# A change to a kernel

A Trainium2 kernel in raw Bass. Each change is traced through the code before it is run; then its result is given, and at the end why.

## The inputs

From the reference program:

~~~python
D_MODEL = 2048
BATCH = 1
SEQ = 256
DEPTH = 1
N_MEM = 256
MLA_HEADS = 16
QK_NOPE_DIM = 128
QK_ROPE_DIM = 64
V_HEAD_DIM = 128
KV_LORA_RANK = 512
QK_HEAD_DIM = QK_NOPE_DIM + QK_ROPE_DIM
SOFTMAX_SCALE = QK_HEAD_DIM ** -0.5
ROPE_THETA = 10000.0
Q_BLOCK = 128
LRU_WIDTH = D_MODEL
LRU_BLOCKS = 16
LRU_BLOCK_DIM = LRU_WIDTH // LRU_BLOCKS
LRU_CONV_WIDTH = 4
LRU_C = 8.0
X_HEADS = 4
X_HEAD_DIM = 128
D_FF = 5632
FFN_CONV_WIDTH = 3
EPS = 1e-6
Q_COLS = MLA_HEADS * QK_HEAD_DIM
IN_SIZES = (Q_COLS, KV_LORA_RANK, QK_ROPE_DIM, LRU_WIDTH, LRU_WIDTH, D_MODEL, D_MODEL)
IN_COLS = sum(IN_SIZES)
IN_SPLIT_IDX = tuple(int(v) for v in np.cumsum(IN_SIZES)[:-1])
kernel_name = "hybrid_mla_rglru_gated_merge_layer"
~~~

The reference program's inputs, by name, type and shape:

~~~text
x: float32 [1, 256, 2048]
mem: float32 [1, 256, 2048]
positions: int32 [1, 256]
g_pre_mix: float32 [1, 2048]
g_post_mix: float32 [1, 2048]
w_in: float32 [1, 2048, 11840]
g_ckv: float32 [1, 512]
w_ukv: float32 [1, 512, 4096]
w_o_mla: float32 [1, 2048, 2048]
w_conv_lru: float32 [1, 4, 2048]
b_conv_lru: float32 [1, 2048]
w_rg: float32 [1, 16, 128, 128]
b_rg: float32 [1, 16, 128]
w_ig: float32 [1, 16, 128, 128]
b_ig: float32 [1, 16, 128]
lru_lambda: float32 [1, 2048]
w_o_lru: float32 [1, 2048, 2048]
w_out: float32 [1, 2048, 2048]
g_pre_x: float32 [1, 2048]
g_post_x: float32 [1, 2048]
g_mem: float32 [1, 2048]
w_cq: float32 [1, 2048, 512]
w_ck: float32 [1, 2048, 512]
w_cv: float32 [1, 2048, 512]
w_co: float32 [1, 512, 2048]
g_pre_ffn: float32 [1, 2048]
g_post_ffn: float32 [1, 2048]
w_up: float32 [1, 2048, 11264]
w_fconv: float32 [1, 3, 11264]
b_fconv: float32 [1, 11264]
w_down: float32 [1, 5632, 2048]
~~~

## The kernel

This version passes the check below. Parts that the changes do not touch are left out, as marked.

~~~python
from contextlib import ExitStack
import concourse.bass as bass
from concourse import mybir
F32 = mybir.dt.float32
F32R = mybir.dt.float32r
I32 = mybir.dt.int32
ALU = mybir.AluOpType
ACT = mybir.ActivationFunctionType
AX = mybir.AxisListType.X
P = 128
D = 2048
T = 256
KT = D // P
# ... lines 14 to 21 left out
EPS = 1e-6
SLOTS = 4
LEAD = 2
OFF_CKV = HEADS * QH
OFF_LX = OFF_CKV + RANK + ROPE
OFF_LY = OFF_LX + D
OFF_GM = OFF_LY + D
OFF_GL = OFF_GM + D
X_GROUPS = [(0, 1), (1, 1), (2, 2), (4, 4), (8, 4), (12, 4)]
X_GROUP = [n for n, (_, count) in enumerate(X_GROUPS) for _ in range(count)]
CKV_BANKS = [3, 7]
# ... lines 33 to 39 stand in the diff
SCALE = QH ** -0.5
TERMS = [(0, 0), (1, 0), (0, 1)]
XSCALE = 128 ** -0.5
Q_ORDER = [1, 2, 0]
NEG = -1e30
G_PRE_MIX, G_POST_MIX, G_PRE_X, G_POST_X, G_MEM, G_PRE_FFN, G_POST_FFN, B_CONV = range(0, 128, 16)
W_CONV, B_RG, B_IG, LAM, G_CKV = 128, 192, 208, 224, 240
W_F, B_F = 256, 640
class Phase:
    def __init__(self, after, trips, ends, crosses=True):
# ... lines 50 to 54 left out
        self.used, self.done, g = [], [], 0
        for e in ends:
            self.done += [g + j + 1 for j in range(e)]
# ... lines 58 to 75 left out
class Tally:
    def __init__(self, eng, sem):
        self.eng, self.sem, self.n, self.off = eng, sem, 0, 0
    def mark(self, ins):
        ins.then_inc(self.sem, 1)
        self.n += 1
        return ins
    def now(self):
        return self.off + self.n
    def wait(self):
        self.eng.wait_ge(self.sem, self.now())
    def link(self, ins):
        self.mark(ins)
        self.wait()
# ... lines 90 to 108 left out
def build(nc, a, out):
# ... lines 110 to 120 left out
    with ExitStack() as ctx:
        def sb(name, shape, dt=F32):
            return ctx.enter_context(nc.sbuf_tensor(name, shape, dt))
        def sem(name):
            return ctx.enter_context(nc.semaphore(name))
        raw = sb("raw", [P, SLOTS, 2048])
        wsp = sb("wsp", [P, SLOTS, 2, 2048], F32R)
        hsp = sb("hsp", [P, KT, 2 * T], F32R)
        asp = sb("asp", [P, KT, 2 * T], F32R)
        big_a = sb("big_a", [P, KT, T])
        big_b = sb("big_b", [P, KT, T])
        scr = sb("scr", [P, 4096])
        cr = sb("cr", [P, 4, T])
        par = sb("par", [P, 6 * P])
        ident = sb("ident", [P, P])
        ones = sb("ones", [P, P])
        mask = sb("mask", [P, 3 * P])
        pos_i = sb("pos_i", [P, T], I32)
# ... lines 139 to 144 stand in the diff
            return scr[:, c * T:(c + n) * T]
        a_tok = big_a[:, :, :].rearrange("p (m k) t -> p m (k t)", m=2)
        b_tok = big_b[:, :, :].rearrange("p (m k) t -> p m (k t)", m=2)
        out_sb = raw[:, 0:2, :]
        x3_tok, y_tok = a_tok, b_tok
        g_row, sq_junk = raw[:, 2, :], raw[:, 3, :]
        yg = scr[:, :].rearrange("p (m d) -> p m d", m=2)
        ckv_tok = scr[:, 0:4 * T].rearrange("p (m d) -> p m d", m=2)
        ckv_junk = [s(8, 2), s(10, 2)]
        ckv_diag, x_diag = ([cur[:, n * P:(n + 1) * P] for n in at] for at in ((0, 1), (2, 3)))
# ... lines 155 to 171 left out
        junk, junk3 = ([scr[:, n * T:(n + 2) * T] for n in at] for at in ((0, 2), (12, 14)))
# ... lines 173 to 178 left out
        landed = [sem(f"landed{n}") for n in range(SLOTS)]
        hi_done, lo_done, gemm_step = sem("hi_done"), sem("lo_done"), sem("gemm_step")
        cross_done, tile_out = sem("cross_done"), sem("tile_out")
        dve_self, pool_self = sem("dve_self"), sem("pool_self")
        x_in = [sem(f"x_in{n}") for n in range(len(X_GROUPS))]
        x_rows_in = [sem(f"x_rows_in{m}") for m in range(2)]
        par_in, pos_in, gate_w_in, mem_in, x2_in = (
            sem(n) for n in ("par_in", "pos_in", "gate_w_in", "mem_in", "x2_in"))
        out_stored = sem("out_stored")
        consts_made, mask_made = sem("consts_made"), sem("mask_made")
        lam_exp, kv_cur = sem("lam_exp"), sem("kv_cur")
        g_in0, par_ready = sem("g_in0"), sem("par_ready")
        x_sq, x_hi, x_lo, x_diag_made, x_row_mm, x_row_out = (
            sem(n) for n in ("x_sq", "x_hi", "x_lo", "x_diag_made", "x_row_mm", "x_row_out"))
        first_in = [sem(f"first_in{c}") for c in range(2)]
        first_hi, first_lo = sem("first_hi"), sem("first_lo")
        h_scaled, h_hi, h_lo = sem("h_scaled"), sem("h_hi"), sem("h_lo")
        ckv_mm, ckv_sq, ckv_out, ckv_scaled, ckv_turned, ckv_hi, ckv_lo = (
            sem(n) for n in ("ckv_mm", "ckv_sq", "ckv_out", "ckv_scaled", "ckv_turned", "ckv_hi", "ckv_lo"))
        var_ready, root_ready = sem("var_ready"), sem("root_ready")
        angle_ready, table_ready = sem("angle_ready"), sem("table_ready")
        rot_done, roped = sem("rot_done"), sem("roped")
        scores_done, neg_max, exps_done, sums_inv, probs_ready, probs_turned, probs_copied, pv_done, o_hi, o_lo = (
            sem(n) for n in ("scores_done", "neg_max", "exps_done", "sums_inv", "probs_ready", "probs_turned",
                             "probs_copied", "pv_done", "o_hi", "o_lo"))
        conv_done, gates_mm, gates_act, lru_t, lru_root, lru_a, lru_scan, y_act, hrg, hrg_hi, hrg_lo = (
            sem(n) for n in ("conv_done", "gates_mm", "gates_act", "lru_t", "lru_root", "lru_a", "lru_scan",
                             "y_act", "hrg", "hrg_hi", "hrg_lo"))
        lru_rc = sem("lru_rc")
        merged_out, m_turned, m_hi, m_lo = sem("merged_out"), sem("m_turned"), sem("m_hi"), sem("m_lo")
        mem_sq, mem_cols_in, mem_hi, mem_lo, mem_diag_made, mem_row_mm, mem_row_out = (
            sem(n) for n in ("mem_sq", "mem_cols_in", "mem_hi", "mem_lo", "mem_diag_made", "mem_row_mm", "mem_row_out"))
        rms_ready = sem("rms_ready")
        g_mix_in, wo_mm, wo_sq, wo_gain = (sem(n) for n in ("g_mix_in", "wo_mm", "wo_sq", "wo_gain"))
# ... lines 213 to 219 stand in the diff
        dn_done, y_out, g_in = sem("dn_done"), sem("y_out"), sem("g_in")
        fin_sq, fin_out = sem("fin_sq"), sem("fin_out")
        def wo_ready(eng, n):
            if n % 4 == 3:
                eng.wait_ge(gemm_step, PH_WO.g0 + 8 * (n // 4 + 1))
            else:
                eng.wait_ge(wo_mm, 3 * (n // 4) + n % 4 + 1)
        def co_ready(eng, n):
# ... lines 228 to 231 left out
        def wo_cols(n):
            return n // 2 % 2, slice((n // 4) * 1024 + (n % 2) * 512, (n // 4) * 1024 + (n % 2 + 1) * 512)
        def quarter(b):
            return slice(b * 512, (b + 1) * 512)
# ... lines 236 to 239 left out
        def load_rows(eng, m):
            eng.dma_start(a_tok[:, m, :], x_tok[:, m, :]).then_inc(x_rows_in[m], 16)
# ... lines 242 to 244 left out
        def xst(h, n):
            at = 64 + 8 * h + 2 * n
            return st[:, at:at + 2]
        def col(base, m):
            return par[:, bass.ds(m + base, 1)]
        def piece_size(ph, i, c):
            if ph is PH_A:
                return 2 * (RANK + ROPE) if c < ph.n else 8 * QH
            if ph is PH_Q0 and c < ph.n:
                return 8 * QH
            last = isinstance(i, int) and i == ph.trips - 1
            if (ph is PH_Q and not (last and c >= ph.n)) or (ph is PH_UKV and last and c >= ph.n):
# ... lines 257 to 271 left out
        def _(sp):
            def piece(ph, i, c, k, cols, src):
# ... lines 274 to 276 left out
                dst = raw[:, slot, 0:k * cols].rearrange("p (k c) -> p k c", k=k)
# ... lines 278 to 345 left out
            for c in range(4):
                piece(PH_CO, 0, c, 1, D, w_co[:, c:c + 1, :])
# ... lines 348 to 357 left out
            sp.dma_start(g_row, a["g_post_ffn"].to_broadcast([P, D])).then_inc(g_in, 16)
            for m in range(2):
                for b in range(4):
                    sp.wait_ge(fin_out, 4 * m + b + 1)
                    cols = slice(b * 512, (b + 1) * 512)
                    sp.dma_start(out_tok[:, m, cols], out_sb[:, m, cols]).then_inc(out_stored, 16)
            sp.wait_ge(out_stored, 128)
        @block.tensor
        def _(pe):
# ... lines 367 to 445 left out
            def turn(src_tok, k, bank, col, done):
                for m in range(2):
                    mm = pe.transpose(ps[:, bank, col + m * P:col + (m + 1) * P], src_tok[:, m, k * P:(k + 1) * P], ident[:, :])
                mm.then_inc(done, 1)
# ... lines 450 to 491 left out
            def turn_ckv():
# ... lines 493 to 495 left out
                for j in range(RT):
                    for m in range(2):
                        at = (j % 2) * T + m * P
# ... lines 499 to 583 left out
            for i in range(PH_OM.trips):
                for c in range(8):
                    token_piece(PH_OM, i, c, asp, [0, 1, 2, 3])
# ... lines 587 to 609 left out
            def turn_merged(ks):
                for k in ks:
# ... lines 612 to 615 left out
                    turn(a_tok, k, 4 + k // 2 % 4, (k % 2) * T, m_turned)
            def o_lru(i):
                last = isinstance(i, int) and i == PH_OL.trips - 1
                for c in range(8):
                    if c == 4:
                        pe.wait_ge(hrg_lo, KT)
                    token_piece(PH_OL, i, c, hsp if c < 4 else asp, [0, 1, 2, 3])
# ... lines 623 to 628 left out
            for p in range(16):
# ... lines 630 to 633 left out
                for m, k in [(m, k) for m in range(2) for k in pair] if p == 0 else [(m, k) for k in pair for m in range(2)]:
                    if p == 0 and k == 0:
                        pe.wait_ge(tile_out, PH_OL.t_end - 2 + 2 * m)
                    for b in range(2):
                        at = (k % 2) * 1024 + b * 512
                        mm = rows_mm(4 * (p // 8) + 2 * m + b, hsp, k, m, p % 4, slice(at, at + 512), k == 0, k == KT - 1)
# ... lines 640 to 644 left out
            def turn_x2(c):
                for k in X2_TURNS[c]:
# ... lines 647 to 650 left out
                    turn(a_tok, k, 4 + k // 2 % 4, (k % 2) * T, x2_turned)
# ... lines 652 to 654 left out
            for u in range(2):
                wide_unit(PH_CK, 0, u, asp, between=turn_x2)
# ... lines 657 to 665 left out
            def x_turn(h):
                pe.wait_ge(probs_ready, 32 + 2 * (h + 1))
                for m in range(2):
                    for q in range(2):
                        mm = pe.transpose(ps[:, 4 + h, m * T + q * P:m * T + (q + 1) * P],
                                          XP[h][:, q, m * P:(m + 1) * P], ident[:, :])
# ... lines 672 to 680 left out
            for c in range(4):
                arrive(PH_CV, 0, c)
                u, h = c // 2, c % 2
                for m in range(2):
# ... lines 685 to 689 left out
                    for k in range(8):
                        f, l = h == 0 and k == 0, h == 1 and k == 7
                        token_tile(PH_CV, 2 * u + m, m, lambda _, two, k=k: rhs(k, two), 8 * h + k, 1, asp, f, l,
# ... lines 693 to 702 left out
            def co(c, m, bs=range(4)):
                arrive(PH_CO, 0, c)
                pe.wait_ge(o_lo, HEADS // 2 + (XH if m else c + 1))
                for b in bs:
                    if (c, m) == (0, 0) and b % 2 == 0:
                        pe.wait_ge(tile_out, PH_CV.t_end - 2 + b)
                    mm = rows_mm(4 * m + b, hsp, c, m, c, quarter(b), c == 0, c == 3)
                    if c == 3 and (m, b) != (1, 3):
                        mm.then_inc(co_mm, 1)
                if m and bs[-1] == 3:
# ... lines 713 to 726 stand in the diff
                for _ in range(count):
                    pe.matmul(ps[:, 1, 0:P], ident[:, :], ident[:, :], start=True, stop=True)
            co(0, 0)
            x_pv(2)
            x_pv(3)
            co(1, 0)
            co(0, 1)
            co(1, 1)
            for m in range(2):
                for b in range(4):
                    for c in (2, 3):
                        co(c, m, [b])
# ... lines 739 to 755 stand in the diff
                        for m in range(2):
                            mm = pe.matmul(ps[:, 4, m * P:(m + 1) * P], ones[:, :], diag[m], start=True, stop=True)
                        mm.then_inc(rr_mm, 1)
                    wide_unit(up, i, 0, asp, ready=x3_ready if first else None)
                    wide_piece(up, i, 2, asp)
                    if first:
                        rr_sum()
                    wide_piece(up, i, 3, asp)
# ... lines 764 to 769 left out
                def dn_mm(c, k, m, b, first, last):
                    return rows_mm(4 * m + b, hsp, k, m, c, quarter(b), first, last)
# ... lines 772 to 804 left out
        def _(act):
            act.dma_start(par[:, 0:KT], a["tables"][:, 0:KT]).then_inc(g_in0, 16)
            load_half(act, 0, 0)
            def root(n, out_, in_, scale=1.0):
                act.wait_ge(var_ready, n)
                act.activation(out_, in_, ACT.Sqrt, scale=scale).then_inc(root_ready, 1)
            def hi(ph, i, c):
# ... lines 812 to 816 left out
                elif not isinstance(i, int) or ph.g(i, 0) > 0:
# ... lines 818 to 820 left out
                act.activation(wsp[:, p0 % SLOTS, 0, 0:n], raw[:, p0 % SLOTS, 0:n], ACT.Copy).then_inc(hi_done, 1)
            def cross(ph, i, j, slot=None, bank=None, scaled=None, scale=1.0):
                slot = j % 4 if slot is None else slot
                bank = j % 4 if bank is None else bank
                act.wait_ge(gemm_step, ph.g(i, ph.done[j]))
                if not isinstance(i, int) or ph.t(i, j) >= 3:
                    act.wait_ge(tile_out, ph.t(i, j) - 2)
                if scaled is not None:
                    act.wait_ge(up_ready, scaled)
                act.activation(cr[:, slot, :], ps[:, bank, T:2 * T], ACT.Copy, scale=scale).then_inc(cross_done, 1)
            def gate(ph, i, j, bank, dst, scale=1.0):
                act.wait_ge(gemm_step, ph.g(i, ph.done[j]))
                act.wait_ge(tile_out, ph.t(i, j))
                act.activation(dst, ps[:, bank, :], ACT.Sigmoid, scale=scale).then_inc(tile_out, 1)
            act.wait_ge(consts_made, 1)
            act.activation(st[:, 95:96], ones[:, 0:1], ACT.Sqrt)
            def x_high(ks):
                for k in ks:
                    act.wait_ge(x_in[X_GROUP[k]], 16)
                    act.activation(hsp[:, k, 0:T], big_b[:, k, :], ACT.Copy, scale=par[:, G_PRE_MIX + k:G_PRE_MIX + k + 1]).then_inc(x_hi, 1)
            def x_square(m):
                act.wait_ge(x_rows_in[m], 16)
                act.activation(a_tok[:, m, :], a_tok[:, m, :], ACT.Square, accum_out=nst[:, 3, 8 + m:9 + m]).then_inc(x_sq, 1)
            def half_high(c, k):
                act.wait_ge(landed[c] if k else first_in[c], 16)
                cols = slice(k * half, (k + 1) * half)
                act.activation(wsp[:, c, 0, cols], raw[:, c, cols], ACT.Copy).then_inc(hi_done if k else first_hi, 1)
# ... lines 848 to 861 left out
            root(1, nst[:, 3, 10:12], nst[:, 3, 8:10])
            cross(PH_A, 0, 0, slot=3, bank=4)
            for m in range(2):
# ... lines 865 to 868 left out
                act.activation(ckv_junk[m], ps[:, CKV_BANKS[m], :], ACT.Square, accum_out=nst[:, 2, 8 + m:9 + m]).then_inc(ckv_sq, 1)
            hi(PH_Q0, 0, 2)
            root(2, nst[:, 2, 10:12], nst[:, 2, 8:10])
            def half_turn(src):
                for at in (0, 64):
                    for to, frm in ((at, at + 32), (at + 32, at)):
                        act.activation(ROTT[to:to + 32, :], src[frm:frm + 32, :], ACT.Copy).then_inc(rot_done, 1)
            hi(PH_Q0, 0, 3)
            act.wait_ge(par_in, 16)
            for j in range(RT):
                act.wait_ge(ckv_turned, j - j % 2 + 2)
                act.activation(asp[:, j, 0:T], ps[:, 5 + j // 2, (j % 2) * T:(j % 2 + 1) * T], ACT.Copy,
                               scale=par[:, G_CKV + j:G_CKV + j + 1]).then_inc(ckv_hi, 1)
# ... lines 882 to 898 left out
            def attention(u, ph, i, between):
# ... lines 900 to 913 left out
                for e in range(2):
                    act.wait_ge(probs_turned, u * 2 + e + 1)
                    act.activation(PT[e], ps[:, 5 + 2 * e, 0:384], ACT.Copy).then_inc(probs_copied, 1)
# ... lines 917 to 919 left out
                act.activation(asp[:, bass.ds(u * 2, 2), 0:T], ps[:, 6, :].rearrange("p (e t) -> p e t", e=2),
                               ACT.Copy).then_inc(o_hi, 1)
# ... lines 922 to 926 left out
            def gm_gates(i, half):
                for m in range(2):
                    gate(PH_GM, i, 2 * half + m, [1, 2, 0, 3][2 * half + m], a_tok[:, m, quarter(2 * i + half)],
                         scale=nst[:, 3, 14 + m:15 + m])
            act.wait_ge(par_ready, 2)
            act.activation(st[:, 48:64], st[:, 32:48], ACT.Exp, scale=-1.0).then_inc(lam_exp, 1)
            attention(HEADS // 2 - 1, PH_GM, 0, lambda part: part and gm_gates(0, 0))
            for m in range(2):
                act.dma_start(b_tok[:, m, :], mem_tok[:, m, :]).then_inc(mem_in, 16)
# ... lines 936 to 944 left out
            for i in range(PH_OM.trips):
                for c in range(8):
                    hi(PH_OM, i, c + LEAD)
                    if i == 0 and c < 2:
                        act.wait_ge(mem_in, 32)
                        act.activation(scr[:, 2048:4096], b_tok[:, c, :], ACT.Square, accum_out=st[:, c:c + 1]).then_inc(mem_sq, 1)
# ... lines 951 to 955 left out
                    if (i, c) in H_PAIRS:
                        n = H_PAIRS.index((i, c))
                        act.wait_ge(h_scaled, n + 1)
                        act.activation(hsp[:, 2 * n:2 * n + 2, 0:T], HT[n % 2], ACT.Copy).then_inc(h_hi, 1)
# ... lines 960 to 963 left out
            def y_hi(i):
                for e in range(2):
                    act.wait_ge(hrg, i * 2 + e + 1)
                    act.activation(asp[:, bass.ds(i * 2 + e, 1), 0:T].rearrange("p a t -> p (a t)"), YY[e],
                                   ACT.Copy).then_inc(hrg_hi, 1)
            def lru(i):
# ... lines 970 to 979 left out
                for e in range(2):
                    act.wait_ge(gates_mm, i * 2 + e + 1)
                    for g, (buf, b) in enumerate(((RG, B_RG), (IG, B_IG))):
                        act.activation(buf[e], ps[:, 4 + e, g * T:(g + 1) * T], ACT.Sigmoid,
                                       bias=par[:, bass.ds(i * 2 + b + e, 1)]).then_inc(gates_act, 1)
                for e in range(2):
                    act.wait_ge(gates_act, i * 4 + 2 * e + 2)
                    act.activation(TH[e], RG[e], ACT.Tanh, scale=par[:, bass.ds(i * 2 + LAM + e, 1)]).then_inc(lru_t, 1)
                for e in range(2):
                    act.wait_ge(lru_t, i * 2 + e + 1)
                    act.activation(SQT[e], TH[e], ACT.Sqrt, scale=4.0).then_inc(lru_root, 1)
# ... lines 991 to 998 left out
            def merged_hi(ks):
                for k in ks:
                    act.wait_ge(m_turned, k - k % 2 + 2)
                    act.activation(hsp[:, k, 0:T], ps[:, 4 + k // 2 % 4, (k % 2) * T:(k % 2 + 1) * T], ACT.Copy).then_inc(m_hi, 1)
            def o_lru(i):
                first, last = (isinstance(i, int) and i == n for n in (0, PH_OL.trips - 1))
                for c in range(8):
                    hi(PH_OL, i, c + LEAD)
                    if first and c == 0:
                        y_hi(PH_LRU.trips - 1)
                        act.dma_start(g_res, a["g_post_mix"].to_broadcast([P, D])).then_inc(g_mix_in, 16)
# ... lines 1010 to 1019 left out
            def mem_high(ks):
                for k in ks:
                    act.activation(asp[:, k, 0:T], big_b[:, k, :], ACT.Copy, scale=par[:, G_MEM + k:G_MEM + k + 1]).then_inc(mem_hi, 1)
            def square(out_, in_, norm, m, b):
                return act.activation(out_, in_, ACT.Square, accum_out=nst[:, norm, 4 * m + b:4 * m + b + 1])
# ... lines 1025 to 1031 left out
            def root2(n, norm, ms):
                root(n, nst[:, norm, 10 + ms.start:10 + ms.stop], nst[:, norm, 8 + ms.start:8 + ms.stop])
            for p in range(16):
# ... lines 1035 to 1043 left out
                if p == 4:
                    act.wait_ge(m_lo, KT)
                    act.dma_start(a_tok, x_tok).then_inc(x2_in, 16)
                if p == 8:
                    wo_square(range(4))
            def x2_high(ks):
                for k in ks:
                    act.wait_ge(x2_turned, k - k % 2 + 2)
                    act.activation(hsp[:, k, 0:T], ps[:, 4 + (k // 2) % 4, (k % 2) * T:(k % 2 + 1) * T], ACT.Copy,
                                   scale=par[:, G_PRE_X + k:G_PRE_X + k + 1]).then_inc(x2_hi, 1)
            def x2_square(ns):
                for n in ns:
# ... lines 1056 to 1059 left out
                    square(junk[n % 2], a_tok[:, m, quarter(b)], 1, m, b).then_inc(x2_sq, 1)
            for c in range(4):
                hi(PH_CK, 0, c + LEAD)
                if c == 0:
                    wo_square(range(4, 8))
                    root2(4, 0, slice(0, 2))
                    act.wait_ge(wo_gain, 8)
                    act.dma_start(g_res, a["g_post_x"].to_broadcast([P, D])).then_inc(g_x_in, 16)
# ... lines 1068 to 1071 left out
            for c in range(4):
# ... lines 1073 to 1082 left out
                if c == 2:
                    root2(5, 1, slice(0, 2))
            def x_exps(h):
                act.wait_ge(neg_max, HEADS + h + 1)
                for q in range(2):
                    act.activation(XP[h][:, q, :], ps[:, 4 + h, q * T:(q + 1) * T], ACT.Exp,
                                   bias=xst(h, 1)[:, q:q + 1], scale=nst[:, 1, 16 + q:17 + q], accum_out=xst(h, 2)[:, q:q + 1]).then_inc(exps_done, 1)
            def x_copy(h):
                act.wait_ge(probs_turned, HEADS + h + 1)
                act.activation(XP[h], ps[:, 4 + h, :].rearrange("p (m t) -> p m t", m=2), ACT.Copy).then_inc(probs_copied, 1)
            def co_hi(h):
                act.wait_ge(pv_done, HEADS // 2 + h + 1)
                act.activation(hsp[:, h, 0:T], ps[:, 4 + h, 0:T], ACT.Copy).then_inc(o_hi, 1)
            for c in range(4):
                hi(PH_CV, 0, c + LEAD)
                if c == 1:
                    for h in range(XH):
                        x_exps(h)
                    for e in range(2):
                        cross(PH_CV, 0, e, scale=st[:, 26 + e:27 + e])
                if c == 2:
                    for h in range(XH):
                        x_copy(h)
            for h in range(2):
                co_hi(h)
            for e in range(2):
                cross(PH_CV, 0, 2 + e, scale=st[:, 26 + e:27 + e])
            hi(PH_CO, 0, 2)
            for h in range(2, XH):
                co_hi(h)
# ... lines 1113 to 1120 stand in the diff
                if m:
                    act.wait_ge(x3_sq, 1)
                else:
                    act.wait_ge(co_gain, 8)
                act.activation(x3_junk, a_tok[:, m, :], ACT.Square, accum_out=nst[:, 3, 8 + m:9 + m]).then_inc(x3_sq, 1)
            hi(PH_CO, 0, 4)
            hi(PH_CO, 0, 5)
            for m in range(2):
                for b in range(4):
                    co_ready(act, 4 * m + b)
# ... lines 1131 to 1137 stand in the diff
            x3_square(0)
            hi(PH_UP[0], 0, 3)
            x3_square(1)
            for n, ((f0, fn), up, dn) in enumerate(zip(GROUPS, PH_UP, PH_DN)):
                def up_round(i, first=False):
                    def bias(v):
                        for e in range(2):
                            act.wait_ge(up_ready, i * 4 + 2 * f0 + 2 * v + e + 1)
                            m = i * 2 + f0 + e + v * FT
                            act.activation(UC[2 * v + e], UR[2 * v + e], ACT.Identity, scale=col(W_F + 2 * P, m),
                                           bias=col(B_F, m)).then_inc(up_bias, 1)
# ... lines 1149 to 1155 left out
                    if first:
                        root2(8, 3, slice(0, 2))
                        hi(up, i, 4)
                        hi(up, i, 5)
                    bias(0)
# ... lines 1161 to 1168 left out
                    bias(1)
                    for e in range(2):
                        act.wait_ge(hid_out, i * 2 + f0 + e + 1)
                        act.activation(hsp[:, bass.ds(i * 2 + e, 1), 0:T].rearrange("p a t -> p (a t)"), HID[e],
                                       ACT.Copy).then_inc(hid_hi, 1)
# ... lines 1174 to 1191 left out
        def _(dve):
# ... lines 1193 to 1201 left out
            def add(ph, i, j, dst, slot=None, bank=None):
                slot = j % 4 if slot is None else slot
                bank = j % 4 if bank is None else bank
                dve.wait_ge(cross_done, ph.x(i, j) + 1)
                return dve.tensor_tensor(dst, ps[:, bank, 0:T], cr[:, slot, :], ALU.add)
            def tile_at(buf, m):
                return buf[:, bass.ds(m, 1), :].rearrange("p a t -> p (a t)")
            def small_rms(n, src_sem, count):
                dve.wait_ge(src_sem, count)
                dve.tensor_scalar(st[:, 2:4], st[:, 0:2], 1.0 / D, EPS, ALU.mult, ALU.add).then_inc(var_ready, 1)
                dve.wait_ge(root_ready, n)
                newton(st[:, 2:4], st[:, 4:6], st[:, 6:8], st[:, 26:28])
            def newton(v, root_, r0, r):
                own.link(dve.reciprocal(r0, root_))
                own.link(dve.tensor_tensor(r, r0, r0, ALU.mult))
                own.link(dve.tensor_tensor(r, r, v, ALU.mult))
                own.link(dve.tensor_scalar(r, r, -0.5, 1.5, ALU.mult, ALU.add))
                ins = dve.tensor_tensor(r, r, r0, ALU.mult)
# ... lines 1220 to 1223 left out
            def tok_rms(n, norm, ms, sq_sem, count):
                v, root_, r0, r = (nst[:, norm, at + ms.start:at + ms.stop] for at in (8, 10, 12, 14))
                dve.wait_ge(sq_sem, count)
                own.link(dve.tensor_reduce(v, nst[:, norm, 0:8].rearrange("p (m b) -> p m b", m=2)[:, ms, :], AX, ALU.add))
                dve.tensor_scalar(v, v, 1.0 / D, EPS, ALU.mult, ALU.add).then_inc(var_ready, 1)
                dve.wait_ge(root_ready, n)
# ... lines 1230 to 1235 left out
            def half_low(c, k):
                dve.wait_ge(hi_done if k else first_hi, c + 1)
                cols = slice(k * half, (k + 1) * half)
                dve.tensor_tensor(wsp[:, c, 1, cols], raw[:, c, cols], wsp[:, c, 0, cols].bitcast(F32),
# ... lines 1240 to 1242 left out
            own.link(dve.tensor_scalar(hsp[:, 0, 0:T], big_b[:, 0, :], par[:, G_PRE_MIX:G_PRE_MIX + 1], None, ALU.mult))
# ... lines 1244 to 1252 left out
            for c in range(8):
# ... lines 1254 to 1256 left out
                if c == 2:
                    dve.wait_ge(pos_in, 32)
                    own.link(dve.tensor_copy(COS, pos_i[:, :]))
                    own.link(dve.tensor_scalar(COS, COS, invf[:, 0:1], None, ALU.mult))
                    own.link(dve.tensor_scalar(SIN, COS, 1.0 / (2 * PI), MAGIC, ALU.mult, ALU.add))
                    own.link(dve.tensor_scalar(SIN, SIN, -MAGIC, None, ALU.add))
                if c == 3:
                    for part in TWO_PI:
                        own.link(dve.scalar_tensor_tensor(out=COS, in0=SIN, scalar=-part, in1=COS, op0=ALU.mult, op1=ALU.add))
# ... lines 1266 to 1271 left out
            dve.tensor_scalar(v, v, 1.0 / D, EPS, ALU.mult, ALU.add).then_inc(var_ready, 1)
            dve.wait_ge(root_ready, 1)
            newton(v, nst[:, 3, 10:12], nst[:, 3, 12:14], r)
            for m in range(2):
                dve.tensor_scalar(x_diag[m], ident[:, :], nst[:, 3, 14 + m:15 + m], None, ALU.mult).then_inc(x_diag_made, 1)
# ... lines 1277 to 1281 left out
            own.wait()
# ... lines 1283 to 1287 left out
            dve.tensor_scalar(v, v, 1.0 / RANK, EPS, ALU.mult, ALU.add).then_inc(var_ready, 1)
# ... lines 1289 to 1295 left out
            dve.wait_ge(root_ready, 2)
            newton(v, nst[:, 2, 10:12], nst[:, 2, 12:14], nst[:, 2, 14:16])
            for m in range(2):
                dve.tensor_scalar(ckv_diag[m], ident[:, :], nst[:, 2, 14 + m:15 + m], nst[:, 3, 14 + m:15 + m], ALU.mult, ALU.mult).then_inc(ckv_scaled, 1)
# ... lines 1300 to 1314 left out
            def q_out(ph, i):
# ... lines 1316 to 1318 left out
                for n, b in enumerate(Q_ORDER):
                    dve.wait_ge(cross_done, ph.x(i, n) + 1)
                    if b == 0:
                        ins = dve.tensor_tensor(QN[0], ps[:, b, 0:T], cr[:, n, :], ALU.add)
                    else:
                        for src, dst, to in moves[b]:
                            ins = dve.tensor_tensor(dst[to, :], ps[src, b, 0:T], cr[src, n, :], ALU.add)
                    ins.then_inc(tile_out, 1)
            q_out(PH_Q0, 0)
            def ukv(i):
                for c in range(4):
                    if (i, c) != (0, 0):
                        lo(PH_UKV, i, c + LEAD)
                    for j in range(2):
                        add(PH_UKV, i, 4 * c + j, bank=3 + j, dst=tile_at(big_a, i * 8 + 2 * c + j)).then_inc(tile_out, 1)
                    if (i, c) == (0, 0):
                        lo(PH_UKV, i, c + LEAD)
                    for m in range(2):
                        add(PH_UKV, i, 4 * c + 2 + m, bank=5 + m, dst=b_tok[:, m, bass.ds(i * 1024 + c * T, T)]).then_inc(tile_out, 1)
# ... lines 1338 to 1347 left out
            def attention(u, ph, i, between, per=0):
# ... lines 1349 to 1352 left out
                for e in range(2):
                    dve.wait_ge(scores_done, u * 2 + e + 1)
                    for q in range(2):
                        cols = slice(P * q, P * q + P * (q + 1))
                        own.mark(dve.scalar_tensor_tensor(out=PR[e][:, cols], in0=ps[:, 3 + e, cols], scalar=nst[:, 3, 16 + q:17 + q],
                                                          in1=mask[:, cols], op0=ALU.mult, op1=ALU.add))
                    own.wait()
# ... lines 1360 to 1371 left out
                dve.tensor_tensor(asp[:, bass.ds(u * 2, 2), T:2 * T], ps[:, 6, :].rearrange("p (e t) -> p e t", e=2),
                                  asp[:, bass.ds(u * 2, 2), 0:T].bitcast(F32), ALU.subtract).then_inc(o_lo, 1)
# ... lines 1374 to 1382 left out
            e_, s_, s2, p_ = st[:, 48:64], st[:, 32:48], st[:, 64:80], st[:, 80:96]
# ... lines 1384 to 1397 left out
            def gated(i, half):
                for m in range(2):
                    j = 2 * half + m
                    dve.wait_ge(gemm_step, PH_OM.g(i, PH_OM.done[j]))
# ... lines 1402 to 1408 left out
            for i in range(PH_OM.trips):
                for c in range(8):
                    n = H_PAIRS.index((i, c)) if (i, c) in H_PAIRS else None
                    if n is not None:
# ... lines 1413 to 1415 left out
                        own.wait()
# ... lines 1417 to 1420 left out
                    if i == 0 and c == 2:
                        small_rms(3, mem_sq, 2)
                        for m in range(2):
                            dve.tensor_scalar(diag[m], ident[:, :], st[:, 26 + m:27 + m], None, ALU.mult).then_inc(mem_diag_made, 1)
# ... lines 1425 to 1430 left out
            def lru(i):
# ... lines 1432 to 1441 left out
                for d in (1, 2, 3):
                    for e in range(2):
                        dve.wait_ge(dve_self, own.now() - 1 + (e if d == 3 else 0))
                        ins = dve.scalar_tensor_tensor(out=XC[e][:, d:T], in0=XR[e][:, 0:T - d],
# ... lines 1446 to 1479 left out
            def o_lru(i):
# ... lines 1481 to 1489 left out
                for m in range(2):
                    dve.wait_ge(gemm_step, PH_OL.g(i, PH_OL.done[2 + m]))
                    dve.wait_ge(tile_out, PH_OL.t(i, 2 + m))
                    dve.tensor_tensor(OLG[m], OLG[m], ps[:, 2 + m, :], ALU.mult).then_inc(tile_out, 1)
                for m in range(2):
                    dve.wait_ge(tile_out, PH_OL.t(i, 2 + m) + 1)
                    g = a_tok[:, m, bass.ds(i * 512, 512)]
                    dve.tensor_tensor(g, g, OLG[m], ALU.add).then_inc(merged_out, 1)
            rounds(dve, PH_OL, o_lru, first_apart=True, last_apart=True)
            def mem_low(ks):
                for k in ks:
                    dve.wait_ge(mem_hi, k + 1)
                    dve.scalar_tensor_tensor(out=asp[:, k, T:2 * T], in0=big_b[:, k, :],
                                             scalar=par[:, G_MEM + k:G_MEM + k + 1], in1=asp[:, k, 0:T].bitcast(F32),
                                             op0=ALU.mult, op1=ALU.subtract).then_inc(mem_lo, 1)
            def wo_gains(ns):
                for n in ns:
                    dve.wait_ge(wo_sq, n + 1)
                    m, cols = wo_cols(n)
                    dve.tensor_tensor(b_tok[:, m, cols], ps[:, n, :], g_res[:, cols], ALU.mult).then_inc(wo_gain, 1)
            def make_diag(norm, m):
                dve.tensor_scalar(diag[m], ident[:, :], nst[:, norm, 14 + m:15 + m], None, ALU.mult).then_inc(diag_made, 1)
# ... lines 1512 to 1523 left out
            def x2_add(b):
                for m in range(2):
                    x = a_tok[:, m, quarter(b)]
                    dve.scalar_tensor_tensor(out=x, in0=b_tok[:, m, quarter(b)], scalar=nst[:, 0, 14 + m:15 + m], in1=x,
# ... lines 1528 to 1534 left out
            for c in range(4):
                lo(PH_CK, 0, c + LEAD)
                if c == 0:
                    wo_gains(range(4, 8))
                    tok_rms(4, 0, slice(0, 2), wo_sq, 8)
# ... lines 1540 to 1545 left out
                if c % 2:
                    for e in range(2):
                        own.mark(add(PH_CK, 0, c - 1 + e, CKT[c - 1 + e]))
                    own.wait()
# ... lines 1550 to 1554 left out
            for c in range(4):
# ... lines 1556 to 1561 left out
                if c == 2:
                    tok_rms(5, 1, slice(0, 2), x2_sq, 8)
                    dve.tensor_scalar(nst[:, 1, 16:18], nst[:, 1, 14:16], XSCALE, None, ALU.mult).then_inc(x2_scale, 1)
                    dve.tensor_scalar(nst[:, 1, 18:20], nst[:, 1, 14:16], -XSCALE, None, ALU.mult).then_inc(x2_scale, 1)
            def x_max(h):
                dve.wait_ge(scores_done, HEADS + h + 1)
                own.link(dve.tensor_reduce(xst(h, 0), ps[:, 4 + h, :].rearrange("p (q t) -> p q t", q=2), AX, ALU.max))
                dve.wait_ge(x2_scale, 2)
                dve.tensor_tensor(xst(h, 1), xst(h, 0), nst[:, 1, 18:20], ALU.mult).then_inc(neg_max, 1)
            def x_norm(h):
                dve.wait_ge(exps_done, 2 * HEADS + 2 * h + 2)
                own.link(dve.reciprocal(xst(h, 3), xst(h, 2)))
# ... lines 1574 to 1597 left out
                v_rows(2 + e, CVT[:, e, T:2 * T])
            lo(PH_CO, 0, 2)
            for h in range(2, XH):
                co_lo(h)
            lo(PH_CO, 0, 3)
            def co_gains(m, bs):
                for b in bs:
                    dve.wait_ge(co_sq, 4 * m + b + 1)
                    dve.tensor_tensor(b_tok[:, m, quarter(b)], ps[:, 4 * m + b, :], g_res[:, quarter(b)],
# ... lines 1607 to 1628 stand in the diff
                dve.scalar_tensor_tensor(out=r, in0=r, scalar=1.5, in1=r0, op0=ALU.add, op1=ALU.mult).then_inc(rms_ready, 1)
                rms_n[0] += 1
                dve.wait_ge(rms_ready, rms_n[0])
            lo(PH_CO, 0, 4)
            lo(PH_CO, 0, 5)
            dve.wait_ge(g_x_in, 16)
            co_gains(0, range(3))
            co_norm(0)
            x3_add(0, 0)
# ... lines 1638 to 1650 stand in the diff
            x3_low(range(8, KT))
            for n, ((f0, fn), up, dn) in enumerate(zip(GROUPS, PH_UP, PH_DN)):
                n0 = own.n
                def up_round(i, first=False):
                    def sums(v):
                        for j in (2 * v, 2 * v + 1):
                            add(up, i, j, cr[:, j, :]).then_inc(tile_out, 1)
                    def unit(v):
                        for e in range(2):
                            dve.wait_ge(tile_out, up.t(i, 2 * v + e) + 1)
                            dve.tensor_tensor(UR[2 * v + e], cr[:, 2 * v + e, :], RR, ALU.mult).then_inc(up_ready, 1)
                        for e in range(2):
# ... lines 1663 to 1665 left out
                            own.mark(dve.scalar_tensor_tensor(out=buf[:, 1:T], in0=src[:, 0:T - 1], scalar=col(W_F + P, m),
# ... lines 1667 to 1675 left out
                    if first:
                        v = nst[:, 3, 8:10]
                        dve.wait_ge(x3_sq, 2)
                        dve.tensor_scalar(v, v, 1.0 / D, EPS, ALU.mult, ALU.add).then_inc(var_ready, 1)
                    sums(0)
                    if first:
                        dve.wait_ge(root_ready, 8)
                        newton(v, nst[:, 3, 10:12], nst[:, 3, 12:14], nst[:, 3, 14:16])
# ... lines 1684 to 1686 left out
                        dve.wait_ge(rr_mm, 1)
                        own.link(dve.tensor_copy(RR, ps[:, 4, 0:T]))
# ... lines 1689 to 1732 left out
            def gain(m, b):
                cols = slice(b * 512, (b + 1) * 512)
                dve.wait_ge(y_out, 8 * (len(GROUPS) - 1) + 4 * m + b + 1)
                own.mark(dve.tensor_tensor(yg[:, m, cols], y_tok[:, m, cols], g_row[:, cols], ALU.mult))
            def fin_rms(m):
                v, root_, r0, r = (st[:, at + m:at + m + 1] for at in (2, 4, 6, 26))
                dve.wait_ge(fin_sq, 4 * m + 4)
                own.link(dve.tensor_reduce(st[:, 48 + m:49 + m], st[:, 40 + 4 * m:44 + 4 * m], AX, ALU.add))
                dve.tensor_scalar(v, st[:, 48 + m:49 + m], 1.0 / D, EPS, ALU.mult, ALU.add).then_inc(var_ready, 1)
                dve.wait_ge(root_ready, 9 + m)
                newton(v, root_, r0, r)
            def fin(m, b):
                cols = slice(b * 512, (b + 1) * 512)
                dve.scalar_tensor_tensor(out=out_sb[:, m, cols], in0=yg[:, m, cols], scalar=st[:, 26 + m:27 + m],
                                         in1=x3_tok[:, m, cols], op0=ALU.mult, op1=ALU.add).then_inc(fin_out, 1)
# ... lines 1748 to 1754 left out
            own.wait()
            for b in range(4):
                dn_y(1, b)
                fin(0, b)
                gain(1, b)
            fin_rms(1)
            own.wait()
            for b in range(4):
                fin(1, b)
        @block.gpsimd
# ... lines 1765 to 1770 stand in the diff
                               pattern=[[-1, P]], channel_multiplier=1).then_inc(consts_made, 1)
            own.link(pool.memset(mask[:, :], 0.0))
            for q in range(2):
                blk = mask[:, 2 * q * P:(2 * q + 1) * P]
                ins = pool.affine_select(out=blk, in_=blk, compare_op=ALU.is_ge, fill=NEG, base=0, pattern=[[-1, P]],
                                         channel_multiplier=1)
                ins.then_inc(mask_made, 1)
            def attention(u):
# ... lines 1779 to 1781 left out
                pool.tensor_copy(scr[:, 768:1280].rearrange("p (m d) -> p m d", m=2), b_tok[:, :, bass.ds(u * T, T)]).then_inc(kv_cur, 1)
# ... lines 1783 to 1799 left out
            def lru(i):
# ... lines 1801 to 1803 left out
                for e in range(2):
                    pool.wait_ge(gates_act, i * 4 + 2 * e + 2)
                    own.mark(pool.tensor_tensor(IG[e], IG[e], XC[e], ALU.mult))
                    pool.wait_ge(lru_root, i * 2 + e + 1)
                    pool.wait_ge(lru_rc, i * 2 + e + 1)
                    own.mark(pool.tensor_tensor(SQT[e], SQT[e], RC[e], ALU.mult))
                    own.link(pool.tensor_scalar(RC[e], RC[e], 2.0, -1.0, ALU.mult, ALU.add))
# ... lines 1811 to 1815 left out
            for (f0, fn), up in zip(GROUPS, PH_UP):
                def up_round(i):
                    for e in range(2):
                        done = i * 2 + f0 + e
                        pool.wait_ge(gelu_done, done + 1)
# ... lines 1821 to 1829 left out
def kernel(**inputs):
# ... lines 1831 to 1838 left out
    for at, name in TABLES:
        cols = np.asarray(inputs[name][0]).reshape(-1, P).T
        tables[:, at:at + cols.shape[1]] = cols
# ... lines 1842 to 1844 left out
    for name in ("x", "mem"):
        cols = np.asarray(inputs[name][0]).T.reshape(KT, P, T).transpose(1, 0, 2)
        arrays[name + "_cols"] = np.ascontiguousarray(cols).reshape(P, KT * T)
# ... lines 1848 to 1850 left out
    out = nc.dram_tensor("out", (1, T, D), F32, kind="ExternalOutput").ap()
# ... lines 1852 to 1854 left out
~~~

## The check

Each version is built for the chip and then run in the instruction-level simulator with its race detector on. The run must end, and the outputs must be finite and agree with the reference within bounds. A version can fail by a data race, a semaphore race, a deadlock, NaN or inf, wrong values, a read of memory that it has not written, or a refusal by the build. The simulator fills memory that was never written with NaN and refuses most reads of bytes that still belong to an earlier tile.

## Change 1, to the kernel above

~~~diff
--- before.py
+++ after.py
@@ -33,7 +33,7 @@
 H_PAIRS = [(0, 1), (0, 6), (1, 0), (1, 1), (1, 2), (1, 4), (1, 5), (1, 6)]
 X2_TURNS = [range(0), range(8), range(0), range(8, 16)]
 X2_EVICTS = [range(0), range(0), range(8), range(0)]
-X3_BANKS = [2, 3, 4, 5, 6, 7, 2, 3]
+X3_AT = [(2, 0), (3, 0)] + [(b, n) for b in (4, 5, 6, 7, 2, 3, 4) for n in range(2)]
 TWO_PI = (6.28125, 0.0019350051879882812, 3.019916050561733e-07)
 MAGIC = 12582912.0
 PI = 3.141592653589793
@@ -139,6 +139,7 @@
         invf = sb("invf", [P, 1])
         cur = sb("cur", [P, 512])
         st = sb("st", [P, 96])
+        eps = sb("eps", [P, 1])
         nst = sb("nst", [P, 4, 20])
         ps = ctx.enter_context(nc.psum_tensor("ps", [P, 8, 512], F32))
         def s(c, n=1):
@@ -213,7 +214,8 @@
         x2_out, x2_sq, x2_scale, x2_turned, x2_hi, x2_lo = (
             sem(n) for n in ("x2_out", "x2_sq", "x2_scale", "x2_turned", "x2_hi", "x2_lo"))
         g_x_in, co_mm, co_sq, co_gain, diag_made = (sem(n) for n in ("g_x_in", "co_mm", "co_sq", "co_gain", "diag_made"))
-        x3_turned, x3_hi, x3_lo, x3_sq, rr_mm = (sem(n) for n in ("x3_turned", "x3_hi", "x3_lo", "x3_sq", "rr_mm"))
+        x3_turned, x3_hi, x3_lo, x3_sq, x3_half, co_part, rr_mm = (
+            sem(n) for n in ("x3_turned", "x3_hi", "x3_lo", "x3_sq", "x3_half", "co_part", "rr_mm"))
         x3_out = [sem(f"x3_out{m}") for m in range(2)]
         up_ready, up_bias, up_conv, gelu_done, hid_out, hid_hi, hid_lo = (
             sem(n) for n in ("up_ready", "up_bias", "up_conv", "gelu_done", "hid_out", "hid_hi", "hid_lo"))
@@ -713,14 +715,15 @@
                     mm.then_inc(gemm_step, 1)
             def turn_x3(m, ks):
                 for k in ks:
-                    if k % 4 == 0:
+                    if m == 1 and k == 0:
+                        pe.wait_ge(x3_half, 1)
+                    elif k % 4 == 0 or (m, k) == (1, 2):
                         pe.wait_ge(x3_out[m], k // 4 + 1)
-                    if 4 <= k < 12 and k % 2 == 0:
-                        pe.wait_ge(co_gain, 3 + k // 2)
-                    if k == 12:
-                        pe.wait_ge(x3_lo, 4)
-                    at = (k % 2) * T + m * P
-                    mm = pe.transpose(ps[:, X3_BANKS[k // 2], at:at + P], a_tok[:, m, k * P:(k + 1) * P], ident[:, :])
+                    if 2 <= k < 10 and k % 2 == 0:
+                        pe.wait_ge(co_gain, 4 + k // 2)
+                    bank, n = X3_AT[k]
+                    at = n * T + m * P
+                    mm = pe.transpose(ps[:, bank, at:at + P], a_tok[:, m, k * P:(k + 1) * P], ident[:, :])
                     if m:
                         mm.then_inc(x3_turned, 1)
             def keep_warm(count):
@@ -739,17 +742,19 @@
             turn_x3(0, range(4))
             keep_warm(2)
             turn_x3(0, range(4, 8))
-            keep_warm(4)
-            turn_x3(1, range(8))
+            keep_warm(3)
+            turn_x3(1, range(4))
             for n, ((f0, fn), up, dn) in enumerate(zip(GROUPS, PH_UP, PH_DN)):
                 enter(up, [0, 1, 2, 3])
                 if n:
                     pe.wait_ge(y_out, 8 * n - 4)
                 def up_round(i, first=False):
                     def x3_ready(k):
-                        if k in (3, 7):
+                        if k == 2:
+                            turn_x3(1, range(4, 8))
+                        if k in (6, 10):
                             for m in range(2):
-                                turn_x3(m, range(k + 5, k + 9))
+                                turn_x3(m, range(k + 2, k + 6))
                         pe.wait_ge(x3_lo, k + 1)
                     def rr_sum():
                         pe.wait_ge(diag_made, 2)
@@ -1113,8 +1118,9 @@
             hi(PH_CO, 0, 3)
             def x3_high(ks):
                 for k in ks:
-                    act.wait_ge(x3_turned, k - k % 2 + 2)
-                    act.activation(asp[:, k, 0:T], ps[:, X3_BANKS[k // 2], (k % 2) * T:(k % 2 + 1) * T], ACT.Copy,
+                    act.wait_ge(x3_turned, k + 1 if k < 2 else k - k % 2 + 2)
+                    b, n = X3_AT[k]
+                    act.activation(asp[:, k, 0:T], ps[:, b, n * T:(n + 1) * T], ACT.Copy,
                                    scale=par[:, G_PRE_FFN + k:G_PRE_FFN + k + 1]).then_inc(x3_hi, 1)
             def x3_square(m):
                 act.wait_ge(x3_out[m], 4)
@@ -1131,7 +1137,19 @@
                     if 4 * m + b >= 2:
                         act.wait_ge(co_sq, 4 * m + b - 1)
                     square(junk3[b % 2], ps[:, 4 * m + b, :], 2, m, b).then_inc(co_sq, 1)
-                root2(6 + m, 2, slice(m, m + 1))
+                    if m and b < 3:
+                        act.wait_ge(co_sq, 4 + b + 1)
+                        if b:
+                            act.wait_ge(co_part, b)
+                        before = eps[:, :] if b == 0 else nst[:, 2, 19:20] if b == 2 else nst[:, 2, 9:10]
+                        at = 19 if b == 1 else 9
+                        act.activation(nst[:, 2, at:at + 1], nst[:, 2, 4 + b:5 + b], ACT.Identity, scale=1.0 / D,
+                                       bias=before).then_inc(co_part, 1)
+                if m == 0:
+                    root2(6, 2, slice(0, 1))
+            act.wait_ge(co_sq, 8)
+            act.wait_ge(co_part, 3)
+            act.activation(nst[:, 2, 11:12], nst[:, 2, 7:8], ACT.Sqrt, scale=1.0 / D, bias=nst[:, 2, 9:10]).then_inc(root_ready, 1)
             x3_high(range(12))
             hi(PH_UP[0], 0, 2)
             x3_high(range(12, KT))
@@ -1607,22 +1625,31 @@
                                       ALU.mult).then_inc(co_gain, 1)
             def x3_low(ks):
                 for k in ks:
-                    dve.wait_ge(x3_hi, k - k % 2 + 2)
-                    dve.scalar_tensor_tensor(out=asp[:, k, T:2 * T], in0=ps[:, X3_BANKS[k // 2], (k % 2) * T:(k % 2 + 1) * T],
+                    dve.wait_ge(x3_hi, k + 1 if k < 2 else k - k % 2 + 2)
+                    b, n = X3_AT[k]
+                    dve.scalar_tensor_tensor(out=asp[:, k, T:2 * T], in0=ps[:, b, n * T:(n + 1) * T],
                                              scalar=par[:, G_PRE_FFN + k:G_PRE_FFN + k + 1], in1=asp[:, k, 0:T].bitcast(F32),
                                              op0=ALU.mult, op1=ALU.subtract).then_inc(x3_lo, 1)
-            def x3_add(m, b):
-                x = a_tok[:, m, quarter(b)]
-                dve.scalar_tensor_tensor(out=x, in0=b_tok[:, m, quarter(b)], scalar=nst[:, 2, 14 + m:15 + m], in1=x,
-                                         op0=ALU.mult, op1=ALU.add).then_inc(x3_out[m], 1)
+            def x3_add(m, b, cols=None, done=None):
+                cols = quarter(b) if cols is None else cols
+                x = a_tok[:, m, cols]
+                dve.scalar_tensor_tensor(out=x, in0=b_tok[:, m, cols], scalar=nst[:, 2, 14 + m:15 + m], in1=x,
+                                         op0=ALU.mult, op1=ALU.add).then_inc(x3_out[m] if done is None else done, 1)
             def co_norm(m):
                 v, root_, r0, r, vh, s_ = (nst[:, 2, at + m:at + m + 1] for at in (8, 10, 12, 14, 16, 18))
-                dve.wait_ge(co_sq, 4 * m + 4)
-                own.link(dve.tensor_reduce(s_, nst[:, 2, 4 * m:4 * m + 4], AX, ALU.add))
-                dve.tensor_scalar(v, s_, 1.0 / D, EPS, ALU.mult, ALU.add).then_inc(var_ready, 1)
-                own.mark(dve.tensor_scalar(vh, s_, -0.5 / D, -0.5 * EPS, ALU.mult, ALU.add))
                 if m == 0:
+                    dve.wait_ge(co_sq, 4)
+                    own.link(dve.tensor_reduce(s_, nst[:, 2, 0:4], AX, ALU.add))
+                    dve.tensor_scalar(v, s_, 1.0 / D, EPS, ALU.mult, ALU.add).then_inc(var_ready, 1)
+                    own.mark(dve.tensor_scalar(vh, s_, -0.5 / D, -0.5 * EPS, ALU.mult, ALU.add))
                     co_gains(0, [3])
+                else:
+                    dve.wait_ge(co_part, 3)
+                    dve.tensor_scalar(vh, v, -0.5, None, ALU.mult).then_inc(var_ready, 1)
+                    dve.wait_ge(var_ready, 7)
+                    dve.wait_ge(co_sq, 8)
+                    own.mark(dve.scalar_tensor_tensor(out=vh, in0=nst[:, 2, 7:8], scalar=-0.5 / D, in1=vh, op0=ALU.mult, op1=ALU.add))
+                    own.wait()
                 dve.wait_ge(root_ready, 6 + m)
                 own.link(dve.reciprocal(r0, root_))
                 own.link(dve.scalar_tensor_tensor(out=r, in0=r0, scalar=vh, in1=r0, op0=ALU.mult, op1=ALU.mult))
@@ -1638,13 +1665,16 @@
             x3_add(0, 1)
             co_gains(1, range(3))
             co_norm(1)
-            x3_add(1, 0)
+            x3_add(1, 0, slice(0, T), x3_half)
+            x3_add(1, 0, slice(T, 2 * T))
+            x3_low(range(2))
             x3_add(1, 1)
+            x3_low(range(2, 4))
+            x3_add(0, 2)
+            x3_low(range(4, 6))
             co_gains(1, [3])
-            x3_low(range(4))
-            x3_add(0, 2)
             x3_add(1, 2)
-            x3_low(range(4, 8))
+            x3_low(range(6, 8))
             x3_add(0, 3)
             dve.wait_ge(co_gain, 8)
             x3_add(1, 3)
@@ -1765,6 +1795,7 @@
         def _(pool):
             own = Tally(pool, pool_self)
             own.mark(pool.memset(ident[:, :], 0.0))
+            pool.memset(eps[:, :], EPS)
             pool.memset(ones[:, :], 1.0).then_inc(consts_made, 1)
             own.wait()
             pool.affine_select(out=ident[:, :], in_=ident[:, :], compare_op=ALU.not_equal, fill=1.0, base=0,
~~~

### Trace

**Step 1, inventory in diff order.**
- `X3_BANKS` becomes `X3_AT`, a 16-entry (bank, half) table.
- New SBUF `eps` [P,1].
- New semaphores `x3_half`, `co_part`.
- PE `turn_x3`: new waits and bank choice; PSUM banks 2–7.
- PE schedule: `keep_warm(3)`, `turn_x3(1, range(4))`; the rest moves into `x3_ready` at k = 2, 6, 10.
- ACT `x3_high`: wait counts and banks.
- ACT m=1 statistics: running sums in `nst[:,2,9]` and `[19]`, then a direct Sqrt into `nst[:,2,11]`.
- DVE `x3_low`, `x3_add` (optional columns), `co_norm(1)` rewritten, calls reordered.
- Pool: memset of `eps`.

**Step 2, table.** k=0 is (2,0) and k=1 is (3,0). Pairs (2,3), (4,5), (6,7), (8,9), (10,11), (12,13), (14,15) lie in banks 4, 5, 6, 7, 2, 3, 4. That is 2+14 = 16 entries. Columns `n*T + m*P` reach at most 512.

**Step 3, are the banks free of the `co` results?** `co` uses bank `4*m+b`; bank 4 is read for the last time by the fifth gain. `pe.wait_ge(co_gain, 4 + k // 2)` gives 5, 6, 7, 8 for k = 2, 4, 6, 8, i.e. banks 4, 5, 6, 7. Each gain itself waits `co_sq, 4*m+b+1`, so ACT's square is finished too. Banks 2 and 3 for k=0,1 need gains 3 and 4: PE waits `x3_out[0]` ≥ 1, and that add follows `co_norm(0)` with its `co_gains(0, [3])` on DVE. The Trainium skill gives VectorE a strict FIFO, and `rms_ready` is waited before the add.

**Step 4, bank reuse.** k=10 (bank 2) is turned inside `x3_ready(6)`, after `x3_ready(5)` waited `x3_lo` ≥ 6, so k=0 has been read by both engines (`x3_lo` follows `x3_hi`). k=12 (bank 3) and k=14 (bank 4) are turned in `x3_ready(10)`, after `x3_lo` ≥ 10; they need 2 and 4. Does `rr_sum`, writing bank 4, now hit k=14,15? It comes after the first unit, and the ready hook for k=15 waits `x3_lo` ≥ 16. The body of `wide_unit` is left out, but the kernel already relies on that hook covering 8–15.

**Step 5, are readers of one bank kept apart?** k=0: ACT waits `x3_turned` ≥ 1 while PE goes on in bank 3; DVE waits `x3_hi` ≥ 1 while ACT goes on in bank 3. k=1 uses 2 and 2. k=2 uses 4 and 4, so PE has left bank 4 before ACT enters, and ACT before DVE. A middle trip, k=8: 10 and 10 for bank 7. Last, k=15: 16 and 16. No two engines meet in a bank.

**Step 6, is the token data ready?** The m=1, k=0 and k=1 turns read columns 0:256; `x3_add(1, 0, slice(0, T), x3_half)` wrote them and PE waits `x3_half` ≥ 1. At k=2 the special case waits `x3_out[1]` ≥ 1, incremented by the second half. The later adds bring it to 2, 3, 4, matching waits at k = 4, 8, 12. Of the adds, ACT's `x3_square(1)` waits only `x3_out[1]` ≥ 4; the half that signals `x3_half` precedes those on the same FIFO.

**Step 7, can the reordered engines lock?** DVE `x3_low(range(2))` needs `x3_hi` 2, hence `x3_turned` 2, hence `x3_half`, which DVE has already given. PE's earlier m=0 turns to k=7 need `co_gain` 7 and `x3_out[0]` 2, both before `co_norm(1)`. `x3_low(2,3)` needs turns 3 and 4, already issued from `turn_x3(1, range(4))`. `x3_low(4,5)` needs `x3_turned` 6 from `x3_ready(2)`: PE arrives there with `x3_lo` ≥ 2 and needs `x3_out[1]` ≥ 2, added before `x3_low(2,3)`.

`x3_ready(6)` needs `x3_lo` 6, `x3_out[0]` 3, `co_gain` 8 and `x3_out[1]` 3; DVE produces all without needing turns past k=7. `x3_low(6,7)` needs turn 8, already made. `x3_add(0,3)` and `(1,3)` follow, then `x3_low(8..)` needs turn 10 from `x3_ready(6)`. At `x3_ready(10)` both `x3_out` are 4. ACT's `hi(PH_UP[0], 0, 2)` keeps its place after `x3_high(range(12))`, for which `x3_ready(6)` supplies turn 12. No cycle appears. `enter` is left out; it already stood before some of the x3 turns.

**Step 8, running sum on ACT.** b=0: `[9] = [4]/D + eps`, after `co_sq` 5. b=1: waits `co_sq` 6, `co_part` 1; `[19] = [5]/D + [9]`. b=2: waits `co_sq` 7, `co_part` 2; `[9] = [6]/D + [19]`, and the read of `[9]` at b=1 is over. Sqrt waits `co_sq` 8, `co_part` 3: `sqrt([7]/D + [9])`, the whole mean plus EPS. Pointer bias with a constant scale is a legal ACTIVATE; `Identity` with a pointer bias is already used. Are columns 9 and 19 still live elsewhere? Column 9 served the ckv norm long before, and ACT's `root2(6, ...)` wait on `var_ready` 6 is after that on DVE. Column 19 was `s_` for m=1, now unread by DVE.

**Step 9, `co_norm(1)`.** After `co_part` 3, `vh = -0.5*[9]` increments `var_ready` to 7, and DVE waits 7. Then, after `co_sq` 8, `vh += -0.5/D*[7]`, followed by `own.wait()`. This equals the old `vh`. `root_ready` 7 comes from the Sqrt, the old `root(7)` having gone. `root2(8, ...)` still finds `var_ready` 8 from the `first` branch, so the numbering holds. ACT needs nothing from DVE between `root2(6)` and the Sqrt, so this handshake ends.

**Step 10, `eps` and space.** Pool writes `eps` before `ones`, whose memset raises `consts_made`; ACT waited `consts_made` ≥ 1 at the start. Could `ones` finish before `eps`? Each Q7 core takes its shares in order and an instruction completes only when all eight are done, so no.

Printed SBUF tensors per partition: 32768+65536+32768+32768+16384×3 = 212992; `cr` 4096, `par` 3072, `ident`, `ones`, `mask`, `pos_i`, `cur` 512+512+1536+1024+2048; `invf`, `st`, `nst` 4+384+320. The sum is 226500, or 226504 with `eps`, under the active 229376 even if padded. The prior total already exceeded 208 KiB, so the scratch reserve cannot be binding here.

**Step 11, weighing.** No fault was found. The riskiest new access is PE's write of k=14,15 and then `rr_sum` into bank 4; the former is closed by `pe.wait_ge(x3_lo, k + 1)` in earlier `x3_ready` calls, the latter by the same wait at k=15. The residual doubt lies in the left-out `wide_unit` and `enter`. The forecast is a pass.

Verdict before the run: it passes the check (chance of passing: 88 in 100).

### Result

The version passed the check. It also gave the right result on a Trainium2 chip.

## Why change 1 passed

A near version deadlocked:

~~~text
DeadlockException: Deadlock detected!
simulate(): machine quiescent with 49 timeline(s) still parked — deadlock:
  core 0 I-10579: parked on SemWait { wait: SyncWait { sync_type: semaphore, id: 217, ant_name: Some("gelu_done"), wait_mode: sem_ge_imm, wait_value: Some(1), wait_reg: None }, receive_overhead_ns: 8 }
  core 0 I-10703: parked on SemWait { wait: SyncWait { sync_type: semaphore, id: 105, ant_name: Some("lo_done"), wait_mode: sem_ge_reg, wait_value: None, wait_reg: Some("SP_tmp_426") }, receive_overhead_ns: 0 }
[cut]
~~~

From that version to this one (the hunks that bear on the fault; 6 others are left out):

~~~diff
--- before.py
+++ after.py
@@ -1656,5 +1664,5 @@
             x3_add(0, 0)
             x3_add(0, 1)
-            co_gains(1, range(2))
+            co_gains(1, range(3))
             co_norm(1)
             x3_add(1, 0, slice(0, T), x3_half)
@@ -1664,10 +1672,9 @@
             x3_low(range(2, 4))
             x3_add(0, 2)
-            co_gains(1, [2])
-            dve.wait_ge(co_gain, 7)
+            x3_low(range(4, 6))
+            co_gains(1, [3])
             x3_add(1, 2)
-            x3_low(range(4, 8))
+            x3_low(range(6, 8))
             x3_add(0, 3)
-            co_gains(1, [3])
             dve.wait_ge(co_gain, 8)
             x3_add(1, 3)
~~~

The tightest place is PE's `turn_x3(0, range(4, 8))`. At k=6, `pe.wait_ge(co_gain, 4 + k // 2)` asks for 7, and PE issues these turns before `turn_x3(1, range(4))`, the only source of the first `x3_turned`. DVE must therefore give gain 7 before its first `x3_low`. `co_gains(1, range(3))` does: gains 5, 6 and 7 precede `co_norm(1)`, and every `x3_low` follows.

The near version had `co_gains(1, range(2))`, which ends at 6; `co_gains(1, [2])` stood after `x3_low(range(2))` and `x3_low(range(2, 4))`. DVE then waited on `x3_hi`, ACT on `x3_turned` 1, and PE on `co_gain` 7: a three-engine cycle.

The printed part of the message names only waiters on `gelu_done` 1 and a register-valued `lo_done`. Both are likely downstream: the FFN's first gelu is never reached and the weight pipeline backs up. The three engines of the cycle are not in the printed part, so the cycle is read from the code.

The other late gain is harmless. Gain 8 follows `x3_low(range(4, 6))`, which needs `x3_turned` 6; `x3_ready(2)` brings it to 8, before k=8 is turned in `x3_ready(6)`.

The deciding rule comes from the code: a wait's increment must not lie behind work that the waiter issues later.

The trace in hindsight. The forecast was right. Step 7 decided it: the m=0 turns to k=7 "need `co_gain` 7 and `x3_out[0]` 2, both before `co_norm(1)`", which is exactly the order the near version lacked. Step 11 ranked bank 4 as the riskiest access; that closes too, but the near version broke at step 7's wait.

The byte total recounts to 226500, or 226504 with `eps`. Step 6's FIFO argument has a firmer closure: DVE waits on `x3_hi`, itself behind `x3_turned` and `x3_half`, before the later adds.

Steps 4, 7 and 11 leaned on the left-out `wide_unit` and `enter`, and step 10's space sum on printed tensors only. The pass and the chip result settle those doubts for this version.

To carry over. When gains that free PSUM banks are moved among the consumers of later PE work, compare each PE wait's count with the increments DVE gives before its first wait on a product that PE issues after that wait.
